# A change to a kernel

A Trainium2 kernel in Tile. Each change is traced through the code before it is run; then its result is given, and at the end why.

## The inputs

From the reference program:

~~~python
D_MODEL = 2048
BATCH = 1
SEQ = 256
DEPTH = 1
DEC_BATCH = 8
DEC_SEQ = 8
PAST_LEN = 2048
PAGE_SIZE = 128
MIX_WIDTH = D_MODEL
RET_HEADS = 4
RET_DK = MIX_WIDTH // (4 * RET_HEADS)
RET_DV = 2 * RET_DK
RET_CHUNK = 128
NSA_HEADS = 8
NSA_KV_HEADS = 2
NSA_HD = MIX_WIDTH // (2 * NSA_HEADS)
NSA_GROUP = NSA_HEADS // NSA_KV_HEADS
CMP_BLOCK = 32
CMP_STRIDE = 16
CMP_HIDDEN = 2 * NSA_HD
SLC_BLOCK = 64
N_SELECT = 16
WINDOW = 512
NSA_QBLOCK = 32
N_BRANCH = 3
D_FF = ((8 * D_MODEL // 3 + 255) // 256) * 256
ROPE_THETA = 10000.0
LN_EPS = 1e-5
ALPHA = (2.0 * DEPTH) ** 0.25
BETA = (8.0 * DEPTH) ** -0.25
RET_Q = RET_HEADS * RET_DK
RET_V = RET_HEADS * RET_DV
NSA_Q = NSA_HEADS * NSA_HD
NSA_KV = NSA_KV_HEADS * NSA_HD
kernel_name = 'hymba_retnet_nsa_macaron_decoder'
F32 = jnp.float32
_first_inputs = setup_inputs
_narrow_inputs = setup_inputs
~~~

The reference program's inputs, by name, type and shape:

~~~text
x_prompt: float32 [1, 256, 2048]
x_sample: float32 [8, 8, 2048]
state_ret: float32 [1, 8, 4, 128, 256]
cache_nsa_kv: float32 [1, 160, 128, 4, 2, 128]
cache_win: float32 [1, 8, 512, 2, 2, 128]
page_table: int32 [8, 16]
ffn1_w_up: float32 [1, 2048, 11264]
ffn1_w_down: float32 [1, 5632, 2048]
ln1_g: float32 [1, 2048]
ln1_b: float32 [1, 2048]
w_in: float32 [1, 2048, 5656]
w_out: float32 [1, 2048, 2048]
ret_gn_g: float32 [1, 1024]
ret_gn_b: float32 [1, 1024]
cmp_pos_k: float32 [1, 32, 128]
cmp_w1_k: float32 [1, 32, 128, 256]
cmp_w2_k: float32 [1, 256, 128]
cmp_pos_v: float32 [1, 32, 128]
cmp_w1_v: float32 [1, 32, 128, 256]
cmp_w2_v: float32 [1, 256, 128]
ln2_g: float32 [1, 2048]
ln2_b: float32 [1, 2048]
ffn2_w_up: float32 [1, 2048, 11264]
ffn2_w_down: float32 [1, 5632, 2048]
ln3_g: float32 [1, 2048]
ln3_b: float32 [1, 2048]
~~~

## The kernel

This version passes the check below. Parts that the changes do not touch are left out, as marked.

~~~python
import math
import numpy as np
import concourse.bass as bass
import concourse.tile as tile
from concourse import mybir
F32 = mybir.dt.float32
F32R = mybir.dt.float32r
I32 = mybir.dt.int32
AF = mybir.ActivationFunctionType
ALU = mybir.AluOpType
AX = mybir.AxisListType
D = 2048
KT = 16
# ... lines 14 to 34 left out
def host_inputs(x_prompt, x_sample, state_ret, cache_nsa_kv, cache_win, page_table,
# ... lines 36 to 41 left out
    m["xT"] = c(x.T.reshape(KT, 128, NT).transpose(1, 0, 2))
    m["vecs"] = c(np.concatenate([vec_tiles(v[0]) for v in (
# ... lines 44 to 136 left out
class Builder:
    def __init__(self, nc, tc, I, O, sb, ps):
        self.nc, self.tc, self.I, self.O, self.sb, self.ps = nc, tc, I, O, sb, ps
# ... lines 140 to 145 left out
        self.free, self.held = ["x0", "x1", "x2", "x3"], {}
# ... lines 147 to 149 left out
        return self.sb.tile(shape, dt, name=f"{tag}_{self.n}", tag=tag, bufs=bufs)
    def p(self, tag, bufs=1):
# ... lines 152 to 156 left out
    def hold(self):
        while not self.free:
            yield lambda: bool(self.free)
        tag = self.free.pop(0)
        ps = self.p(tag)
        self.held[id(ps)] = tag, ps
        return ps
    def drop(self, ps):
        self.free.append(self.held.pop(id(ps))[0])
# ... lines 166 to 168 left out
    def mm3(self, out, wh, wl, xh, xl, start, stop, us=0.136):
        mm = self.nc.tensor.matmul
        mm(out, wh, xh, start=start, stop=False)
        mm(out, wh, xl, start=False, stop=False)
        mm(out, wl, xh, start=False, stop=stop)
        self.clock += 3 * us
    def split(self, hi, lo, src):
        self.nc.scalar.activation(hi, src, AF.Copy)
        self.nc.vector.tensor_tensor(lo, src, hi.bitcast(F32), op=ALU.subtract)
# ... lines 178 to 181 left out
    def tick(self, limit=2):
        for task in self.ready():
            if task[0] <= self.clock and limit:
                self.step(task)
                limit -= 1
    def step(self, task):
# ... lines 188 to 195 left out
    def until(self, cond):
        while not cond():
            task = min(self.ready(), key=lambda a: a[0])
            self.clock = max(self.clock, task[0])
            self.step(task)
# ... lines 201 to 205 left out
    def wstream(self, aps):
        self.wq, self.n_dma, self.n_split, self.n_used = aps, 0, 0, 0
        self.w_limit, self.ahead = 0, 2
# ... lines 209 to 215 left out
    def w_feed(self):
        while True:
            if self.n_dma < min(self.w_limit, len(self.wq)) and self.n_dma - self.n_split < 4 \
                    and self.n_dma < self.n_used + self.ahead + 4:
                self.w_load()
            elif self.n_split < min(self.n_used + self.ahead, self.n_dma):
# ... lines 222 to 224 left out
    def w_split(self):
        i = self.n_split
        r = self.raws.pop(i)
        hi = self.t([128, 1024], f"wh{i % 3}", F32R)
        lo = self.t([128, 1024], f"wl{i % 3}", F32R)
        self.split(hi, lo, r)
        self.halves[i] = (hi, lo)
        self.n_split += 1
    def w_next(self):
# ... lines 234 to 236 left out
        return self.halves.pop(self.n_used - 1)
    def sweep(self, nkt, rhs, evac, pre=None, order=(0, 1, 2, 3)):
        acc = [None] * 4
        nch = nkt // 2
        for c in range(nch):
# ... lines 242 to 244 left out
            for j in range(4):
                if c == 0:
                    acc[j] = self.p(f"m{j}")
                for k in range(2):
                    kt = 2 * c + k
                    xh, xl = rhs(kt)
                    o = k * 512 + order[j] * 128
                    self.mm3(acc[j][:, :NT], wh[:, o:o + 128], wl[:, o:o + 128], xh, xl, kt == 0, kt == nkt - 1)
# ... lines 253 to 255 left out
    def start(self):
        self.x_rings = [self.sb.ring(4 * KT * NT, name=f"x{k}") for k in range(2)]
        self.xh, self.xl = ([self.x_room(k, [128, NT], F32R) for _ in range(KT)] for k in range(2))
# ... lines 259 to 267 left out
    def x_split(self, q):
        for kt in (2 * q, 2 * q + 1):
            self.split(self.xh[kt], self.xl[kt], self.xraw[q][:, kt % 2])
# ... lines 271 to 275 left out
    def x_rhs(self, kt):
        return self.xh[kt], self.xl[kt]
# ... lines 278 to 282 left out
    def ffn_up(self, pre=None, hook=None):
        nc = self.nc
        self.g = [None] * 8
        for s in range(22):
# ... lines 287 to 298 left out
            yield from self.sweep(KT, self.x_rhs, evac, pre if s == 0 else None, (0, 2, 1, 3))
    def ffn_down(self, coef, hook=None):
        rg = {}
        self.ln_begin(coef, ("x2", "x3"))
        def part(q):
# ... lines 304 to 311 left out
            self.split(hi[:, r:r + 2], lo[:, r:r + 2], self.g[i][:, r:r + 2])
# ... lines 313 to 325 left out
    def ln_begin(self, coef, banks, spawn=True):
        ln = self.t([128, 3, NT], "ln")
        self.acc_d, self.acc_q, self.shift = ln[:, 0], ln[:, 1], ln[:, 2]
        self.d = [None] * KT
# ... lines 330 to 334 left out
    def ln_residual(self, coef):
        nc = self.nc
        for m in range(KT):
            t1 = self.t([128, NT], "t", bufs=NTMP)
            nc.scalar.activation(t1, self.xl[m].bitcast(F32), AF.Copy, scale=coef)
            d = self.x_room(1, [128, NT])
            nc.vector.scalar_tensor_tensor(d, self.xh[m].bitcast(F32), coef, t1, op0=ALU.mult, op1=ALU.add)
            self.d[m] = d
            yield 0.8
    def ln_accumulate(self, m):
# ... lines 345 to 353 left out
        else:
            nc.gpsimd.tensor_tensor(self.acc_d, self.acc_d, self.d[m], op=ALU.add)
            nc.gpsimd.tensor_tensor(self.acc_q, self.acc_q, sq, op=ALU.add)
# ... lines 357 to 359 left out
    def ln_evac(self, sw, j, ps):
# ... lines 361 to 363 left out
        self.nc.vector.tensor_tensor(self.d[m], self.d[m], ps, op=ALU.add)
        if sw:
            self.ln_accumulate(m)
            self.put_aside(m)
        elif j == 3:
            self.spawn(self.ln_shift(), 2.0)
        if sw == 3:
            if j == 0:
                if not self.ln_banks:
                    self.until(lambda: len(self.free) > 1)
                    self.ln_banks = self.free[:2]
                self.ln_sums = [self.p(t) for t in self.ln_banks]
                self.free = [t for t in self.free if t not in self.ln_banks]
            if j != 1:
                self.ln_sum()
    def ln_shift(self):
        nc = self.nc
        s = self.t([128, NT], "t", bufs=NTMP)
        nc.gpsimd.tensor_tensor(s, self.d[0], self.d[1], op=ALU.add)
        nc.gpsimd.tensor_tensor(s, s, self.d[2], op=ALU.add)
        nc.gpsimd.tensor_tensor(s, s, self.d[3], op=ALU.add)
        yield 4.0
        pc = yield from self.hold()
        self.mm(pc[:, :NT], self.ones, s, True, True, 0.54)
        nc.scalar.activation(self.shift, pc[:, :NT], AF.Copy, scale=0.5)
        self.drop(pc)
        yield 1.0
        for m in list(range(4, KT)) + list(range(4)):
            nc.vector.tensor_tensor(self.d[m], self.d[m], self.shift, op=ALU.subtract)
            if m == KT - 1:
                self.ln_shifted = True
            if m < 4:
                self.ln_accumulate(m)
                self.put_aside(m)
            yield 0.8
    def act_table(self, func):
        self.nc.scalar.activation(self.small()[:, 0:1], self.eps[:, 0:1], func)
    def ln_sum(self):
        i = self.ln_n
        for ps, src in zip(self.ln_sums, self.ln_last[i - 1] if i else (self.acc_d, self.acc_q)):
            self.mm(ps[:, :NT], self.ones, src, i == 0, i == 4, 0.54)
        self.ln_n += 1
    def ln_stats(self, eps, ahead=4):
        nc = self.nc
        p1, p2 = self.ln_sums
        while self.ln_n < 5:
            self.ln_sum()
        self.ln_last = []
        self.dl, self.rs = self.acc_d, self.acc_q
        self.free += self.ln_banks
        nc.scalar.activation(self.dl, p1[:, :NT], AF.Copy, scale=0.125)
        sq = self.t([128, NT], "t", bufs=NTMP)
        nc.scalar.activation(sq, p1[:, :NT], AF.Square, scale=0.125)
        var = self.t([128, NT], "t", bufs=NTMP)
        nc.vector.scalar_tensor_tensor(var, p2[:, :NT], 0.125, sq, op0=ALU.mult, op1=ALU.subtract)
        std = self.t([128, NT], "t", bufs=NTMP)
        nc.scalar.activation(std, var, AF.Sqrt, bias=self.eps[:, eps:eps + 1])
        for m in range(ahead):
            d = self.d[m]
            (nc.gpsimd if m else nc.vector).tensor_tensor(d, d, self.dl, op=ALU.subtract)
        self.ln_ahead = ahead
        nc.vector.reciprocal(self.rs, std)
    def ln_scale(self, m, shared=True):
        nc, d = self.nc, self.d[m]
        if m >= self.ln_ahead:
            (nc.gpsimd if shared and m % 3 == 9 else nc.vector).tensor_tensor(d, d, self.dl, op=ALU.subtract)
        (nc.gpsimd if shared and m % 3 else nc.vector).tensor_tensor(d, d, self.rs, op=ALU.mult)
    def ln_affine(self, m, col, y):
        self.nc.scalar.activation(y, self.d[m], AF.Identity, bias=self.vecs[:, col + KT + m:col + KT + m + 1],
                                  scale=self.vecs[:, col + m:col + m + 1])
    def ln_tiles(self, col):
        y = {}
        for step in range(KT + 2):
            if step < KT:
                self.ln_scale(step)
            m = step - 1
            if 0 <= m < KT:
                y[m] = self.t([128, NT], "t", bufs=NTMP)
                self.ln_affine(m, col, y[m])
            m = step - 2
            if m >= 0:
                self.xl[m] = self.x_room(1, [128, NT], F32R)
                self.split(self.xh[m], self.xl[m], y.pop(m))
            yield 1.3
    def constants(self):
        nc = self.nc
        self.ones = self.t([128, 128], "ones")
        nc.vector.memset(self.ones, 1.0 / 256.0)
        self.eps = self.t([128, 2], "eps")
        nc.gpsimd.memset(self.eps[:, 0:1], EPS)
        nc.gpsimd.memset(self.eps[:, 1:2], 4.0 * EPS)
        self.vecs = self.t([128, 120], "vecs")
        nc.sync.dma_start(out=self.vecs, in_=self.I["vecs"])
        self.ident = self.t([128, 128], "ident")
        nc.sync.dma_start(out=self.ident, in_=self.I["ident"])
        self.pts = self.t([1, 128], "pts", I32)
        nc.sync.dma_start(out=self.pts, in_=self.I["ptab"])
        self.ptv = self.t([128, 8], "ptv", I32)
        nc.sync.dma_start(out=self.ptv, in_=self.I["ptabv"])
        self.cpos = self.t([128, 2, 32], "cpos")
        nc.sync.dma_start(out=self.cpos, in_=self.I["cpos"])
        self.cw2 = []
        for n in "kv":
            w = self.t([128, 2, 128], f"cw2{n}")
            nc.sync.dma_start(out=w, in_=self.I["cw2" + n])
            self.cw2.append(w)
        self.posc = self.t([128, 4], "posc")
    def table(self, name, names, tag):
        n = sum(names.values())
        tl = self.t([128, 2048], tag)
        self.nc.sync.dma_start(out=tl[:, :n], in_=self.I[name])
        o = 0
        for k, w in names.items():
            setattr(self, "k_" + k, tl[:, o:o + w])
            o += w
    def chunks(self, name):
        a = self.I[name]
        return [a[i] for i in range(a.shape[0])]
    def pages(self, outs, name, b, j):
        a = b * 16 + j
        _, at = self.nc.values_load_multi_w_load_instructions(
            self.pts[0:1, a:a + len(outs)], engines=(mybir.EngineType.SP,), min_val=0, max_val=159,
            skip_runtime_bounds_check_because="a page table holds pages of the pool")
        for out, v in zip(outs, at):
            self.nc.sync.dma_start(out=out, in_=self.I[name][bass.ds(v, 1)].rearrange("o p f -> (o p) f"))
    def value_rows(self):
        nc = self.nc
        f = self.t([128, NT], "t", bufs=NTMP)
        nc.vector.tensor_copy(f[:, 0:8], self.ptv)
        nc.vector.tensor_scalar(f[:, 8:16], f[:, 0:8], 32.0, None, op0=ALU.mult)
        self.vrow = self.t([128, 8, 4], "vrow", I32)
        for c in range(4):
            nc.vector.tensor_scalar(self.vrow[:, :, c], f[:, 8:16], self.k_roff[:, c:c + 1], None, op0=ALU.add)
            yield 0.5
    def positions(self):
        nc = self.nc
        acc = self.sums[:, 0:512].rearrange("p (k f) -> p k f", k=2)
        raw = {0: self.cw_load(0, 0)}
        for n in range(16):
            yield 9.0
            kind, i = divmod(n, 8)
            if n < 15:
                raw[n + 1] = self.cw_load((n + 1) // 8, (n + 1) % 8)
            r = raw.pop(n)
            for k in range(4):
# ... lines 509 to 512 left out
                else:
                    nc.vector.scalar_tensor_tensor(acc[:, kind], w, pos, acc[:, kind], op0=ALU.mult, op1=ALU.add)
# ... lines 515 to 518 left out
        nc.scalar.activation(self.posc, ps[:, 0:8:2], AF.Copy, scale=256.0)
# ... lines 520 to 524 left out
    def cw_split(self, i, r):
        if self.cw[i] is None:
            self.cw[i] = self.t([128, 2, 1024], f"G{i}", F32R)
        self.split(self.cw[i][:, 0], self.cw[i][:, 1], r)
    def cw_sum(self, out, r):
        a = r.rearrange("p (s h f) -> p s h f", s=2, h=2)
        self.nc.gpsimd.tensor_tensor(out.rearrange("p (s f) -> p s f", s=2), a[:, :, 0], a[:, :, 1], op=ALU.add)
    def sums_room(self, i):
        return self.sums[:, 512 * i:512 * i + 512] if i < 4 else self.work[:, 512 * (i % 2):512 * (i % 2) + 512]
    def cs_split(self, i, r):
# ... lines 535 to 537 left out
        self.split(*self.cs[i], r)
# ... lines 539 to 549 left out
    def cx_split(self, n):
# ... lines 551 to 553 left out
        at, src = 0, []
        for room in self.rooms[pair % 2]:
            for x in room:
                x = x.rearrange("p (g r s c) -> p r g s c", r=2, s=16, c=8)[:, :, :, s]
                c = slice(at, at + 8 * x.shape[2])
                self.nc.gpsimd.tensor_tensor(both[:, c].rearrange("p (g c) -> p g c", c=8), x[:, 0], x[:, 1], op=ALU.add)
                src.append((x, c))
                at = c.stop
        for x, c in src:
            view = lambda t: t[:, 0:2, c].rearrange("p t (g c) -> p t g c", c=8)
            self.split(view(hi), view(lo), x)
        self.split(hi[:, 2], lo[:, 2], both)
    def compress(self):
        raw = {}
        for n in range(128):
            pair, s = divmod(n, 16)
            if n == 0:
                self.rr_rest()
            if n < 126:
                self.cx_split(n + 2)
                self.rows_split = n == 125
            p, k = divmod(n - 13, 16)
            if 0 <= p < 6 and k < 8:
                self.cx_load(2 * p + 4 + k // 4, 4 * (k % 4), 4 * (k % 4) + 4)
            if n == 2:
                self.cx_load(3, 8, 16)
            if n in (0, 1, 3, 5, 7, 9):
                i = n // 2 + 3 if n else 2
                room = self.sums_room(i)
                if i > 5:
                    self.cw_sum(room, self.chunk[:, 1024 * (i % 2):1024 * (i % 2) + 1024])
                self.cs_split(i, room)
            if n in (32, 40):
                raw[n // 8 - 4] = self.cw_load(1, n // 8 - 4)
            if s == 0:
                banks = {6: ("x0", "m0", "m3"), 7: ("x2", "x3", "x1")}
                acc = [self.p(t) for t in banks.get(pair, ("x2", "x3", "m1") if pair % 2 else ("x0", "x1", "m0"))]
                if pair == 7:
                    self.free = ["x0"]
            i, s2 = divmod(s, 2)
            hi, lo = self.cx_ring(n)
            for t in range(3):
                for f in range(2):
                    if t < 2:
                        o = (2 * s2 + 1 - t) * 256 + 128 * f
                        wh, wl = (self.cw[i][:, k, o:o + 128] for k in range(2))
                    else:
                        o = s2 * 256 + 128 * f
                        wh, wl = (self.cs[i][k][:, o:o + 128] for k in range(2))
                    self.mm3(acc[t][:, 256 * f:256 * f + 256], wh, wl, hi[:, t], lo[:, t], s == 0 and f == 0,
                             s == 15 and f == 1, 0.11)
                yield
            i, step = divmod(n - 49, 3)
            if 0 <= i < 8 and step == 0:
                r = raw.pop(i)
                self.cw_sum(self.vsum, r)
                self.cw_split(i, r)
                if i < 6:
                    raw[i + 2] = self.cw_load(1, i + 2)
            elif 0 <= i < 8 and step == 1:
                self.cs_split(i, self.vsum)
            if s == 15:
                self.posts += 1
                self.spawn(self.cpost(pair, acc), 0.3 if pair < 7 else 10.0)
            if n == 112:
                self.w_limit, self.ahead = len(self.wq), 0
                self.w_feed()
                self.x_back(range(0, 12, 2))
                self.x_back([14], self.chunk[:, 0:640].rearrange("p (k t) -> p k t", k=2))
            elif n == 117:
                self.spawn(self.x_scale())
            elif n in (118, 123):
                self.ahead += 1
                self.w_feed()
        self.compressed = True
    def x_back(self, tiles, room=None):
        for m in tiles:
            d = self.x_room(0, [128, 2, NT]) if room is None else room
            self.nc.sync.dma_start(out=d, in_=self.x_aside[:, m:m + 2])
            self.d[m:m + 2] = d[:, 0], d[:, 1]
    def gelu(self, hs, u, wait=0.0):
        nc = self.nc
        nc.vector.tensor_scalar(u, u, 0.044715, 1.0, op0=ALU.mult, op1=ALU.add)
        nc.vector.tensor_tensor(u, u, hs, op=ALU.mult)
        yield wait
        nc.scalar.activation(u, u, AF.Tanh, scale=math.sqrt(2.0 / math.pi))
        yield wait
        nc.vector.scalar_tensor_tensor(u, u, 1.0, hs, op0=ALU.add, op1=ALU.mult)
    def cpost(self, pair, acc):
        nc = self.nc
        kind, b = pair // 4, 2 * (pair % 4)
        work = self.work if pair < 7 else self.t([128, 1024], "r0")
        y, u = work[:, 0:512], work[:, 512:1024]
        w2 = self.cw2[kind]
        po = (yield from self.hold()) if pair == 7 else self.p("m2")
        rows = y.rearrange("p (m r v) -> p r m v", r=2, v=2)
        two = lambda a: a.rearrange("p (m v) -> p m v", v=2)
        for f in range(2):
            q, p, c = (a[:, 256 * f:256 * f + 256] for a in acc)
            nc.scalar.activation(u[:, 0:256], q, AF.Copy)
            yield 1.0
            nc.vector.tensor_tensor(rows[:, 1, 0:127], two(p[:, 0:254]), two(u[:, 2:256]), op=ALU.add)
            nc.scalar.activation(rows[:, 1, 127:128], two(p[:, 254:256]), AF.Copy)
            yield 0.6
            nc.vector.tensor_tensor(u[:, 0:256], p, u[:, 0:256], op=ALU.add)
            nc.vector.tensor_tensor(rows[:, 0], two(c), two(u[:, 0:256]), op=ALU.subtract)
            if pair == 7 and f:
                self.free += ["x2", "x3", "x1"]
            yield 1.5
            pc = self.posc[:, 2 * kind + f:2 * kind + f + 1]
            nc.scalar.activation(u, y, AF.Square, bias=pc)
            nc.scalar.activation(y, y, AF.Identity, bias=pc)
            yield 1.5
            yield from self.gelu(y, u, 1.5)
            yield 2.5
            if kind == 0:
                self.mm(po, w2[:, f], u, f == 0, f == 1, 0.86)
            else:
                for k in range(4):
                    g = u[:, 256 * (k // 2):256 * (k // 2) + 256].rearrange("p (n v) -> p n v", v=2)[:, :, k % 2]
                    self.mm(po[:, 128 * k:128 * k + 128], g, w2[:, f], f == 0 and k == 0, f == 1 and k == 3, 0.22)
        if kind == 0:
            nc.scalar.activation(y.rearrange("p (b v n) -> p b n v", b=2, v=2),
                                 po.rearrange("p (b n v) -> p b n v", b=2, v=2), AF.Copy, scale=0.5)
        else:
            nc.scalar.activation(y, po, AF.Copy, scale=0.5)
        if pair == 7:
            self.drop(po)
        nc.gpsimd.dma_start(out=self.c_aside[:, kind, 256 * b:256 * b + 512], in_=y)
        self.posts -= 1
        if pair == 7:
            self.kc, self.vc = (self.t([128, 8, 256], f"K{k}") for k in range(2))
            for k, t in enumerate((self.kc, self.vc)):
                nc.gpsimd.dma_start(out=t.rearrange("p b c -> p (b c)"), in_=self.c_aside[:, k])
            self.kc = self.kc.rearrange("p b (v n) -> p b v n", v=2)
    def rope(self, ps, dst, scale=None):
        nc = self.nc
        sw = self.t([128, NT], "t", bufs=NTMP)
        sc = 1.0 if scale is None else scale
        nc.scalar.activation(sw[0:64], ps[64:128], AF.Copy, scale=sc)
        nc.scalar.activation(sw[64:128], ps[0:64], AF.Copy, scale=sc)
        nc.vector.scalar_tensor_tensor(dst, ps, sc, self.k_ct, op0=ALU.mult, op1=ALU.mult)
        nc.gpsimd.tensor_tensor(sw, sw, self.k_st, op=ALU.mult)
        nc.gpsimd.tensor_tensor(dst, dst, sw, op=ALU.add)
# ... lines 698 to 727 left out
    def w_in_nsa(self):
# ... lines 729 to 766 left out
        def pre(c):
            self.until(lambda: self.x_done >= min(KT, 2 * c + 4))
            if c == 5:
                self.spawn(self.value_rows())
        yield from self.sweep(KT, self.x_rhs, evac_cmp, pre)
        self.spawn(self.prompt_compress(), 1.0)
        yield from self.sweep(KT, self.x_rhs, evac_q(0))
        yield from self.sweep(KT, self.x_rhs, evac_q(1))
# ... lines 775 to 777 left out
        yield from self.sweep(KT, self.x_rhs, evac_slc)
        yield from self.sweep(KT, self.x_rhs, evac_win)
# ... lines 780 to 783 left out
    def gates(self):
        nc = self.nc
        ps = self.p("m0")[:, :NT]
        for c in range(2):
            wh, wl = self.w_next()
            for k in range(8):
                kt = 8 * c + k
                xh, xl = self.x_rhs(kt)
                self.mm3(ps, wh[:, 128 * k:128 * k + 128], wl[:, 128 * k:128 * k + 128], xh, xl, kt == 0, kt == 15)
                if k % 2:
                    yield
        nc.scalar.activation(self.sig, ps, AF.Sigmoid)
        self.spawn(self.gate_rows(), 2.0)
    def gate_rows(self):
        nc = self.nc
        pt = yield from self.hold()
        for i in range(3):
            n = 128 if i < 2 else 64
            nc.tensor.transpose(pt[:n, 128 * i:128 * i + 128], self.sig[:, 128 * i:128 * i + n], self.ident)
        self.clock += 0.33
        nc.scalar.activation(self.gnat, pt[:, 0:256].rearrange("p (q c) -> p q c", q=2)[:, :, 104:128], AF.Copy)
        gs = self.t([128, NT], "t", bufs=NTMP)
        nc.gpsimd.memset(gs[:, 0:24], 0.0)
        nc.vector.tensor_copy(gs[:64, 0:24], pt[:64, 360:384])
        self.drop(pt)
        yield 2.0
        po = yield from self.hold()
        for g in range(4):
            self.mm(po[:, 32 * g:32 * g + 24], self.k_selt[:, 128 * g:128 * g + 128], gs[:, 0:24], True, True, 0.43)
        tm = self.t([128, NT], "t", bufs=NTMP)
        hm = self.k_hm
        for g in range(4):
            nc.vector.tensor_tensor(tm[:, 24 * g:24 * g + 24], po[:, 32 * g:32 * g + 24], hm, op=ALU.mult)
        self.drop(po)
        self.gates_done = True
        nc.vector.tensor_reduce(self.grow, tm[:, 0:96].rearrange("p (g h r) -> p g r h", g=4, h=8),
                                axis=AX.X, op=ALU.add)
    def v_natural(self):
        nc = self.nc
        yield lambda: self.a_count == 4
        src = self.vst + [self.vwt[:, 0], self.vwt[:, 1]]
        for tt in range(3):
            n = 128 if tt < 2 else 64
            pt = yield from self.hold()
            for c in range(4):
                nc.tensor.transpose(pt[:n, 128 * c:128 * c + 128], src[c][:, 128 * tt:128 * tt + n], self.ident)
            self.clock += 0.44
            if tt < 2:
                nc.scalar.activation(self.vnat[:, tt].rearrange("p c d -> p (c d)"), pt, AF.Copy)
            else:
                nc.scalar.activation(self.vnew[0:64].rearrange("p c d -> p (c d)"), pt[0:64, 0:256], AF.Copy)
                nc.vector.tensor_copy(self.vnew[64:128].rearrange("p c d -> p (c d)"), pt[0:64, 256:512])
            self.drop(pt)
            yield 1.5
        self.vn_done = True
    def prompt_compress(self):
        nc = self.nc
        wk = self.vn[:, 1536:1920]
        stage = self.t([128, 2, 1024], "G6")
        def load(n):
            raw = stage[:, n % 2]
            nc.sync.dma_start(out=raw, in_=self.I["cw1" + "kv"[n // 8]][n % 8])
            return raw
        raws = [load(0), load(1)]
        yield 7.0
        for kind in range(2):
            ph = yield from self.hold()
            for i in range(8):
                raw = raws.pop(0)
                for s2 in range(2):
                    s = 2 * i + s2
                    for r in range(2):
                        j = (2 * s + r) % 4
                        o = (s2 * 2 + r) * 256
                        at = 640 * kind + 16 * r + s
                        self.mm(ph[32 * j:32 * j + 32, 0:256], self.kvt[:, at:at + 497:16],
                                raw[:, o:o + 256], s < 2, s >= 14, 0.127)
                if 8 * kind + i < 14:
                    raws.append(load(8 * kind + i + 2))
                yield 2.8
            h4 = wk[:, 0:256]
            nc.scalar.activation(h4, ph[:, 0:256], AF.Copy)
            self.drop(ph)
            yield 1.0
            pf = yield from self.hold()
            for f in range(2):
                self.mm(pf[:, 32 * f:32 * f + 32], h4[:, 128 * f:128 * f + 128], self.k_sum4, True, True, 0.43)
            hs, u = wk[:, 256:320], wk[:, 320:384]
            for f in range(2):
                pc = self.posc[:, 2 * kind + f:2 * kind + f + 1]
                nc.scalar.activation(hs[:, 32 * f:32 * f + 32], pf[:, 32 * f:32 * f + 32], AF.Identity, bias=pc)
                nc.scalar.activation(u[:, 32 * f:32 * f + 32], pf[:, 32 * f:32 * f + 32], AF.Square, bias=pc)
            self.drop(pf)
            yield from self.gelu(hs, u)
            yield 3.0
            po = yield from self.hold()
            w2 = self.cw2[kind]
            if kind == 0:
                for f in range(2):
                    self.mm(po[:, 0:32], w2[:, f], u[:, 32 * f:32 * f + 32], f == 0, f == 1, 0.43)
                for v in range(2):
                    nc.scalar.activation(self.kcp(v), po[:, 0:32], AF.Copy, scale=0.5)
            else:
                for f in range(2):
                    self.mm(po[0:32, 0:128], u[:, 32 * f:32 * f + 32], w2[:, f], f == 0, f == 1, 0.22)
                nc.scalar.activation(self.vcp[0:32], po[0:32, 0:128], AF.Copy, scale=0.5)
            self.drop(po)
            yield 1.0
        self.pc_done = True
    def small(self):
        return self.t([128, 8], "sc", bufs=16)
    def coltile(self, ps, c, lhs, rhs, start, stop, us):
        for j in range(4):
            self.mm(ps[32 * j:32 * j + 32, c], lhs(j), rhs(j // 2, j % 2), start, stop, us)
    def softmax(self, s, sc, gate, after=(0.0, 0.0)):
        nc = self.nc
        nc.vector.tensor_reduce(sc[:, 1:2], s, axis=AX.X, op=ALU.max, negate=True)
        yield after[0]
        nc.scalar.activation(s, s, AF.Exp, bias=sc[:, 1:2], accum_out=sc[:, 2:3])
        yield after[1]
        nc.vector.reciprocal(sc[:, 0:1], sc[:, 2:3])
        if gate is not None:
            nc.vector.tensor_tensor(sc[:, 0:1], sc[:, 0:1], gate, op=ALU.mult)
    def kv_load(self, g, i):
        nc = self.nc
        if self.a_count == 4 and "K1" not in self.ring:
            self.ring[:0] = ["K1", "r1"]
        tl = self.t([128, 2048], self.ring[0])
        self.ring.append(self.ring.pop(0))
# ... lines 913 to 932 left out
    def select(self):
# ... lines 934 to 939 left out
        for g in range(4):
# ... lines 941 to 946 left out
            nc.vector.scalar_tensor_tensor(s, px[:, :128], SCALE, self.k_cs, op0=ALU.mult, op1=ALU.add)
# ... lines 948 to 956 left out
            nc.vector.tensor_reduce(pc[:, 128:160], pc[:, :128].rearrange("p (j h i) -> p j i h", j=4, h=4),
                                    axis=AX.X, op=ALU.add)
# ... lines 959 to 967 left out
            nc.scalar.activation(self.oc[:, g], px[:, 128:256], AF.Copy, scale=self.grow[:, g, 0:1])
# ... lines 969 to 983 left out
            nc.vector.tensor_tensor(r0, r0, r1, op=ALU.add)
            yield 0.8
            nc.vector.tensor_reduce(a[:, 32:62], r0, axis=AX.X, op=ALU.add)
# ... lines 987 to 990 left out
    def sample(self):
# ... lines 992 to 997 left out
        def feed():
            while len(kvq) < len(self.ring) - 1 and order:
                g, i = order.pop(0)
# ... lines 1001 to 1004 left out
        def take():
            self.kv_tags.pop(0)
            return kvq.pop(0)[0]
        feed()
        n_pt = 0
        for g in range(4):
# ... lines 1011 to 1024 left out
            add = nc.vector.scalar_tensor_tensor
            add(sw[:, 0:8], px[:, 0:8], SCALE, self.k_wm, op0=ALU.mult, op1=ALU.add)
            nc.scalar.activation(sw[:, 8:512], px[:, 8:512], AF.Copy, scale=SCALE)
            self.drop(px)
            def new_rows(keys, dst):
                pn = yield from self.hold()
                self.coltile(pn, slice(0, 16), q, lambda b, v: keys(v)[:, gs], True, True, 0.07)
                add(dst, pn[:, 0:16], SCALE, self.k_mn, op0=ALU.mult, op1=ALU.add)
                self.drop(pn)
            for c in range(4):
# ... lines 1035 to 1044 left out
                add(s[:, 512 * c:512 * c + 512].rearrange("p (k r) -> p k r", r=64),
                    px.rearrange("p (k r) -> p k r", r=64), SCALE,
                    self.bm[:, g, 8 * c:8 * c + 8].rearrange("p (k o) -> p k o", o=1).broadcast_to([128, 8, 64]),
                    op0=ALU.mult, op1=ALU.add)
# ... lines 1049 to 1074 left out
            def values(c, vt):
                n, pt = 1 if c == 5 else 4, pts.pop(c)
# ... lines 1077 to 1101 left out
            def last(g=g, po=po, o=o, scw=scw, scs=scs, values=values):
# ... lines 1103 to 1106 left out
                add(o, po[:, 0:128], scw[:, 0:1], self.oc[:, g], op0=ALU.mult, op1=ALU.add)
                add(o, po[:, 128:256], scs[:, 0:1], o, op0=ALU.mult, op1=ALU.add)
                nc.vector.tensor_tensor(o, o, po[:, 256:384], op=ALU.add)
# ... lines 1110 to 1122 left out
    def w_in_ret(self):
# ... lines 1124 to 1153 left out
        yield from self.sweep(KT, self.x_rhs, evac_q)
        yield from self.sweep(KT, self.x_rhs, evac_k)
        self.until(lambda: "r1" in self.ring)
        self.ring.remove("r1")
        yield from self.sweep(KT, self.x_rhs, evac_v(0))
        yield from self.sweep(KT, self.x_rhs, evac_v(1))
        self.rv_all = True
        yield from self.sweep(KT, self.x_rhs, evac_g(0))
# ... lines 1162 to 1167 left out
        yield from self.sweep(KT, self.x_rhs, evac_g(1), pre)
# ... lines 1169 to 1199 left out
    def mixed_storage(self):
# ... lines 1201 to 1204 left out
        for h in range(8):
            self.mh[8 + h] = ma[:, h] if h < 6 else mb[:, h - 6]
            self.ml[8 + h] = mb[:, 2 + h] if h < 4 else mc[:, h - 4]
            self.split(self.mh[8 + h], self.ml[8 + h], self.q_of(h))
    def prompt(self, tag):
        nc = self.nc
        add = nc.vector.scalar_tensor_tensor
# ... lines 1212 to 1219 left out
        while self.heads:
            h = self.heads.pop(0)
# ... lines 1222 to 1229 left out
            add(two[0], pa[:, 32:288].rearrange("p (u n) -> p u n", u=2), SCALE, tri, op0=ALU.mult, op1=ALU.add)
            add(cmp, pa[:, 0:320].rearrange("p (u n) -> p u n", n=32)[:, 0:10:9], SCALE, cm[:, :, v],
                op0=ALU.mult, op1=ALU.add)
# ... lines 1233 to 1239 left out
            nc.scalar.activation(two[1][:, :, 0:128], pv[:, :, 0:128], AF.Copy, scale=SCALE)
            add(two[1][:, :, 128:256], pv[:, :, 128:256], SCALE, tri, op0=ALU.mult, op1=ALU.add)
# ... lines 1242 to 1248 left out
            for i, a in enumerate(parts):
                nc.scalar.activation(a, a, AF.Exp, bias=sc[:, i:i + 1], accum_out=sm[:, i:i + 1])
# ... lines 1251 to 1286 left out
    def k_natural(self):
# ... lines 1288 to 1290 left out
        for tt in range(3):
# ... lines 1292 to 1296 left out
            dec = self.vecs[:, 112:116] if tt < 2 else self.vecs[:, 116:120]
            for h in range(4):
                nc.scalar.activation(self.kn[:n, tt, 128 * h:128 * h + 128], pt[:n, 128 * h:128 * h + 128], AF.Copy,
                                     scale=dec[:n, h:h + 1])
# ... lines 1301 to 1307 left out
    def retention(self, heads, slot):
# ... lines 1309 to 1311 left out
        at, qd = w[:, 0:320], w[:, 320:640]
# ... lines 1313 to 1320 left out
        for h in heads:
            sin = self.state_in.pop(h)
# ... lines 1323 to 1360 left out
            nc.vector.scalar_tensor_tensor(st[:, 0:256], s1, math.exp(128.0 * LG[h]), pb[:, 0:256], op0=ALU.mult, op1=ALU.add)
# ... lines 1362 to 1380 left out
    def group_norm(self, h, o, slot):
# ... lines 1382 to 1385 left out
        for e in range(2):
            self.mm(pb[:, 0:NT], self.ones, o[:, e], e == 0, e == 1, 0.54)
        yield 0.5
        for e in range(2):
            nc.vector.tensor_tensor(o[:, e], o[:, e], pb[:, 0:NT], op=ALU.subtract)
        self.drop(pb)
        yield 0.8
        nc.scalar.activation(sq, o, AF.Square)
        yield 0.8
        pb = yield from self.hold()
        for e in range(2):
            self.mm(pb[:, 0:NT], self.ones, sq[:, e], e == 0, e == 1, 0.54)
        yield 0.5
        nc.scalar.activation(std, pb[:, 0:NT], AF.Sqrt, bias=self.eps[:, 0:1])
        self.drop(pb)
        yield 0.5
        nc.vector.reciprocal(std, std)
        for e in range(2):
            nc.vector.tensor_tensor(o[:, e], o[:, e], std, op=ALU.mult)
        yield 2.5
        for e in range(2):
            i = 2 * h + e
            nc.scalar.activation(o[:, e], o[:, e], AF.Identity, bias=self.vecs[:, 104 + i:105 + i], scale=self.vecs[:, 96 + i:97 + i])
        yield 0.5
        for e in range(2):
            i = 2 * h + e
            nc.gpsimd.tensor_tensor(o[:, e], o[:, e], self.gate_of(i), op=ALU.mult)
        for e in range(2):
            i = 2 * h + e
            yield 0.8
            yield lambda: self.d[8 + i] is not None
            self.mh[i], self.ml[i] = self.xh[i], self.xh[8 + i]
            self.split(self.mh[i], self.ml[i], o[:, e])
        self.norm_busy[slot] = False
        self.n_ret -= 1
    def states(self):
        nc = self.nc
        state = [self.state_load(h, ("G4", "K1", "K0", "r1")[h]) for h in range(4)]
        self.km = [self.t([128, 4, 512], f"G{i}") for i in range(2)]
        for b in range(8):
            self.nc.gpsimd.tensor_scalar(self.km[b // 4][:, b % 4], self.kn[:, 2], self.k_own[:, b:b + 1], None, op0=ALU.mult)
            yield 1.0
        for h in range(4):
            if h == 3:
                yield lambda: self.ln2_begun
            sin = state[h]
            for b in range(0, 8, 2):
                pb = yield from self.hold()
                for u in range(2):
                    self.mm(pb[:, 256 * u:256 * u + 256], self.km[b // 4][:, b % 4 + u, 128 * h:128 * h + 128],
                            self.rv2[:, 256 * h:256 * h + 256], True, True, 0.43)
                two = sin[:, b:b + 2].rearrange("p b e -> p (b e)")
                nc.vector.scalar_tensor_tensor(two, two, math.exp(8.0 * LG[h]), pb, op0=ALU.mult, op1=ALU.add)
                self.drop(pb)
                yield 1.5
            nc.sync.dma_start(out=self.O["rss"][h], in_=sin)
    def ln1_task(self):
        yield 3.0
        self.ln_stats(1, 0)
        self.act_table(AF.Tanh)
    def x_scale(self):
        self.spawn(self.x_parts(), 2.0)
        for step in range(KT + 2):
            if step == 10:
                yield lambda: self.posts == self.compressed
                self.x_back([12])
                self.x_came = True
            if step < KT:
                self.ln_scale(step)
            if step > 1:
                self.ln_affine(step - 2, 0, self.d[step - 2])
                self.x_normal = step - 1
            yield 1.0
    def x_parts(self):
        for m in range(KT):
            yield lambda: self.x_normal > m and self.x_came and (self.compressed if m > 11 else self.rows_split)
            self.xh[m], self.xl[m] = (self.x_room(k, [128, NT], F32R) for k in range(2))
            self.split(self.xh[m], self.xl[m], self.d[m])
            self.x_done = m + 1
            yield 0.5
    def down1_hook(self, c):
        splits = {2: 0, 5: 1, 8: 2, 11: 3, 14: 4, 17: 5, 18: 6, 20: 7}
        loads = {0: 0, 1: 1, 3: 2, 6: 3, 9: 4, 12: 5, 15: 6, 17: 7}
        if c in splits:
            i = splits[c]
            r = self.chunk[:, 1024 * (i % 2):1024 * (i % 2) + 1024]
            self.cw_split(i, r)
            if i < 6:
                self.cw_sum(self.sums_room(i), r)
        if c in loads:
            self.cw_load(0, loads[c])
        if c == 0:
            self.rooms = [[[self.x_room(0, [128, 4096])], [self.raw.rearrange("p k f -> p (k f)")]], None]
            self.work = self.x_room(0, [128, 1024])
        if 8 <= c < 16:
            self.cx_load(0, 2 * c - 16, 2 * c - 14)
        if 16 <= c < 20:
            self.cx_load(1, 4 * c - 64, 4 * c - 60)
        if c == 21:
            self.rr = [self.t([128, 2080], t, F32R) for t in ("r0", "r2")]
            self.cs = [None] * 8
            self.first_splits(0)
    def first_splits(self, i):
        self.cx_split(i)
        self.cs_split(i, self.sums_room(i))
    def rr_rest(self):
        self.first_splits(1)
        self.rr.append(self.t([128, 2080], "r1", F32R))
        d = self.t([128, 2080], "r3")
        self.rooms[1] = [[self.x_room(1, [128, 4096])], [d[:, 0:2048], self.sums]]
        last = self.x_room(1, [128, 512], F32R)
        self.vsum = self.x_room(1, [128, 512])
        tails = [t[:, 1536:2048] for t in self.rr]
        self.cs[6:8] = (tails[0], tails[1]), (tails[2], last)
        self.cx_load(3, 0, 8)
        self.cx_load(2, 0, 16)
    def all(self, upto=None):
        nc = self.nc
        names = ("wup1", "wdn1", "win_nsa", "win_gate", "win_ret", "wout", "wup2", "wdn2")
        lists = {n: self.chunks(n) for n in names}
        q = lists["wup1"] + lists["wdn1"] + lists["win_nsa"][:24] + lists["win_gate"] + lists["win_nsa"][24:]
        q = q + lists["win_ret"] + lists["wout"] + lists["wup2"] + lists["wdn2"]
        self.wstream(q)
        self.w_limit = 176 + 88
        self.start()
        self.main(self.ffn_up(self.start_pre, self.window_copy))
        self.cw = [None] * 8
        self.sums, self.chunk = (self.t([128, 2048], f"K{i}") for i in range(2))
        self.spawn(self.positions())
        self.aside = True
        self.x_aside = nc.dram_tensor("x_aside", (128, KT, NT), F32, kind="Internal").ap()
        self.c_aside = nc.dram_tensor("c_aside", (128, 2, 2048), F32, kind="Internal").ap()
        self.main(self.ffn_down(2 * ALPHA, self.down1_hook))
        self.aside = False
        self.spawn(self.ln1_task())
        self.main(self.compress())
        self.nsa_storage()
        self.table("c1", C1, "G5")
        self.main(self.w_in_nsa())
        self.main(self.w_in_ret())
        self.main(self.w_out())
        self.ln_stats(0)
        tiles = self.ln_tiles(32)
        for _ in range(4):
            next(tiles)
        self.ln2_begun = True
        self.drain()
        def pre(c):
            for _ in range(3):
                next(tiles, None)
        self.main(self.ffn_up(pre))
        self.main(self.ffn_down(2 * ALPHA))
        self.drain()
        self.ln_stats(1, 13)
        for step in range(KT + 1):
            if step < KT:
                self.ln_scale(step, False)
            if step:
                m = step - 1
                if m % 6 == 4:
                    nc.vector.tensor_scalar(self.d[m], self.d[m], self.vecs[:, 64 + m:65 + m], self.vecs[:, 80 + m:81 + m],
                                            op0=ALU.mult, op1=ALU.add)
                else:
                    self.ln_affine(m, 64, self.d[m])
                nc.sync.dma_start(out=self.O["y"][:, m], in_=self.d[m])
    def w_out(self):
        def evac(sw):
            def f(j, ps):
                m = 4 * sw + j
                self.nc.vector.tensor_tensor(self.d[m], self.d[m], ps, op=ALU.add)
            return f
        for sw in range(4):
            yield from self.sweep(8, lambda kt: (self.mh[8 + kt], self.ml[8 + kt]), evac(sw))
        self.until(lambda: self.n_ret == 0)
        self.spawn(self.states())
        for sw in range(4):
            yield from self.sweep(8, lambda kt: (self.mh[kt], self.ml[kt]), lambda j, ps: self.ln_evac(sw, j, ps))
def outputs():
    return {"y": (128, KT, NT), "rsp": (128, 4, 256), "rss": (4, 128, 8, 256), "kvo": (12, 128, NT), "wold": (8, 504, 512)}
def results(r):
    y = r["y"].transpose(2, 1, 0).reshape(NT, D)
    kv = r["kvo"].reshape(6, 2, 128, NT)
    pk = kv[:, :, :, :256].transpose(3, 0, 1, 2)
    sk = kv[:, :, :, 256:].reshape(6, 2, 128, 8, 8).transpose(3, 4, 0, 1, 2)
    c = np.ascontiguousarray
    win = np.concatenate([r["wold"].reshape(8, 504, 2, 2, 128), sk[:, :, 4:]], axis=1)
    return (c(y[None, :256]), c(y[256:].reshape(8, 8, D)),
            c(r["rsp"].transpose(1, 0, 2)[None, None]),
            c(r["rss"].transpose(2, 0, 1, 3)[None]),
            c(pk[None, None, :, :4]), c(sk[None, :, :, :4]),
            c(pk[None, None, :, 4:]), c(win[None]))
def build(nc, tc, I, O, upto=None):
    with tc.tile_pool(name="sb", bufs=1) as sb, \
            tc.tile_pool(name="ps", bufs=1, space=bass.MemoryType.PSUM) as ps, tc.manual_schedule():
        Builder(nc, tc, I, O, sb, ps).all(upto)
def kernel(**inputs):
    import concourse.bacc as bacc
    from concourse.bass_utils import run_bass_kernel_spmd
    arrays = host_inputs(**{k: np.asarray(v) for k, v in inputs.items()})
    nc = bacc.Bacc("TRN2", target_bir_lowering=False, num_devices=1)
    I = {k: nc.dram_tensor(k, a.shape, mybir.dt.from_np(a.dtype), kind="ExternalInput").ap() for k, a in arrays.items()}
    O = {k: nc.dram_tensor(k, s, F32, kind="ExternalOutput").ap() for k, s in outputs().items()}
    with tile.TileContext(nc) as tc:
        build(nc, tc, I, O)
    return results(run_bass_kernel_spmd(nc, [arrays], core_ids=[0]).results[0])
~~~

## The check

Each version is built for the chip and then run in the instruction-level simulator with its race detector on. The run must end, and the outputs must be finite and agree with the reference within bounds. A version can fail by a data race, a semaphore race, a deadlock, NaN or inf, wrong values, a read of memory that it has not written, or a refusal by the build. The simulator fills memory that was never written with NaN and refuses most reads of bytes that still belong to an earlier tile. Tile gives a tile its slot at its first write; tiles of one tag take their slots in the order in which the code first writes them, while other ready work may be reordered; a deadlock over slots is found when the kernel is built. The race detector takes semaphore waits and drains, with what follows from them, as order. Queue order serves between TensorE's matmuls and transposes, except in the row-tile case below; on another engine it does not order a compute instruction's write after an earlier compute instruction's read, whatever the distance. It also counts as data races, when nothing orders them, two engines on one PSUM bank and 32-partition quadrant, reads included; two matmuls from different row tiles of one tiling mode into one bank and quadrant; and two Pool instructions in which different Q7 cores both read or both write the same 16 partitions, the cores being counted from each operand's start partition. A wait on an engine's compute instruction covers its earlier compute instructions. Most reads of SBUF or PSUM bytes last written under another tensor's name are refused, padding included.

## Change 1, to the kernel above

~~~diff
--- before.py
+++ after.py
@@ -623,7 +623,7 @@
             elif n == 117:
                 self.spawn(self.x_scale())
             elif n in (118, 123):
-                self.ahead += 1
+                self.ahead += 2
                 self.w_feed()
         self.compressed = True
     def x_back(self, tiles, room=None):
@@ -845,7 +845,7 @@
             nc.sync.dma_start(out=raw, in_=self.I["cw1" + "kv"[n // 8]][n % 8])
             return raw
         raws = [load(0), load(1)]
-        yield 7.0
+        yield 5.0
         for kind in range(2):
             ph = yield from self.hold()
             for i in range(8):
~~~

### Trace

1. Hunk 1, in `compress`: at n=118 and n=123 `self.ahead` grows by 2 instead of 1, followed by `w_feed()`. It touches the weight raws, the tags `wh0..2` and `wl0..2` ([128,1024] F32R), and the order of ScalarE and VectorE splits.
 Hunk 2, in `prompt_compress`: the pause after the first two stage loads falls from 7.0 to 5.0 clock units. It touches the emission point of `hold()` and of the matmuls on `self.kvt` and `stage` (tag G6).

2. Counter values before n=112. `all` sets `w_limit = 176 + 88` = 264. The up projection runs 22 sweeps of KT/2 = 8 chunks, 176 in all, and 88 chunks follow for the down projection. The compress phase starts with n_used = 264, and since nothing above the limit may be loaded, n_dma = n_split = 264.

3. n=112: `self.w_limit, self.ahead = len(self.wq), 0`, then `w_feed()`. The load condition is n_dma - n_split < 4 and n_dma < 264+0+4, so chunks 264..267 are loaded and n_dma = 268. The split condition is n_split < min(264+0, 268), which is false. No split is made. This is unchanged.

4. n=118: ahead is now 2 (was 1). Split condition: 264 < min(266, 268), so chunk 264 goes to `wh0`/`wl0` (264 % 3 = 0). Loading then allows 268, because 268-265 = 3 < 4 and 268 < 270. Chunk 265 goes to `wh1`/`wl1`, and 269 is loaded. Now n_split = 266 and n_dma = 270. The passing code reaches this depth at n=123, so the only novelty so far is that slot 1 is taken five steps earlier. Whether `cx_ring` keeps anything under those tags stands in left-out lines.

5. n=123: ahead is 4. Split condition: n_split < min(268, n_dma). Chunk 266 goes to `wh2`/`wl2`, loads continue to 271, and then 267 < 268 lets chunk 267 split. 267 % 3 = 0, so `self.t([128, 1024], "wh0", F32R)` is called again while chunk 264 still sits in `halves[264]`.

6. Could there be a second slot for `wh0`? The call `self.t([128, 1024], f"wh{i % 3}", F32R)` passes no bufs, and the pool is opened with `bufs=1`. The three-way ring is made by the tag names themselves, so each tag has one slot. The default of `t` is in a left-out line, but the naming by i % 3 and the original ahead of 2 (two ahead plus the one in use) agree with one slot each.

7. Is chunk 264 read before the split of 267? Its readers are the matmuls of the first sweep in `w_in_nsa`, through `w_next`, and `self.main(self.w_in_nsa())` follows `self.main(self.compress())`. Thus the ScalarE activation that first writes the new `wh0` is emitted at n=123 and needs the old tile's release, which depends on matmuls emitted after n=127.

8. Can those matmuls run while ScalarE is stopped at that activation? TensorE first has compress matmuls n=123..127, which read `hi, lo` from `cx_split` (n+2 up to 127, so pairs for 126 and 127 split at n=124, 125 on ScalarE, behind the stopped activation). The sweep also reads `self.xh[kt]`, and `x_parts` demands `self.compressed if m > 11`, so the splits of tiles 12..15 come later on ScalarE too. The build runs under `manual_schedule()`, so the emitted order stands, and ScalarE's queue is strict FIFO by the Trainium skill's page on PSUM. The chain is closed: activation 267 waits for matmuls of 264, TensorE waits for ScalarE splits behind that activation.

9. Might a reordering rescue it? Even with the activation moved later, the same state persists in the sweep: ahead stays 4, and no printed line resets it. Every split i+3 would be emitted before the reads of chunk i are, and the cycle at n=123 is already met first.

10. Hunk 2. The pause only shifts when the task is next stepped. The two loads were issued before it, and the matmuls read `raw` from `stage`, a dependency that Tile tracks. The PSUM bank comes through `hold()`, which yields while `self.free` is empty. `self.kvt` is written by the evac of the compress sweep, and `prompt_compress` is spawned after that sweep has returned, so the writes stand ahead of the reads in code order. That place closes.

11. Weighing: the certain fault is slot `wh0` being asked for by chunk 267 while chunk 264 has its readers still to come. It holds on every run and is expected to surface as a slot deadlock while the kernel is built. An alternative, a refused read of chunk 264's overwritten bytes, would need the slot to be granted without the release. The forecast is a deadlock.

Verdict before the run: it deadlocks (chance of passing: 3 in 100).

### Result

The version deadlocked.

~~~text
DeadlockException: Deadlock detected!
Tile wh0_1048_13389 (needed by I-13391, InstActivation from kernel.py::176) is waiting for a slot of tag 'wh0' of pool 'sb' (bufs=1); all of that tag's slots are held by wh0_1037_13190.
If the tiles on a line above must be live at the same time, raise bufs= for their tag or give some of them another tag.
  line 1588, in kernel: with tile.TileContext(nc) as tc:
~~~

## Trying a fix

Steps 5 and 7 found this fault: I-13391 at kernel.py::176 is chunk 267's ScalarE split, its tile wh0_1048_13389 waiting on chunk 264's wh0_1037_13190. A repair must cap `self.ahead` at 2, also for the sweeps (step 9); the early raise at n=118 can stay.

~~~diff
--- before.py
+++ after.py
@@ -624,5 +624,5 @@
                 self.spawn(self.x_scale())
             elif n in (118, 123):
-                self.ahead += 2
+                self.ahead = 2
                 self.w_feed()
         self.compressed = True
~~~

At n=118 chunks 264 and 265 split into slots 0 and 1; at n=123 the split bound stays 266, so neither 266 nor 267 is asked for. The sweeps start with the former depth of 2. ScalarE reached I-13391, so the earlier split into `wh1` did get its slot. The shorter pause of 5.0 was never reached by the scheduler and may hide a second fault in left-out lines; that is the smaller weight. Chance of passing: 86 in 100.

The patched version passed the check.

The run confirms the cap at 2 and, together with it, the pause of 5.0, which no run tested alone; the patched version was not run on a chip. The patch cures the fault for the check. The early split of chunk 265 at n=118 stays; the second raise is given up, and at n=123 `w_feed()` has nothing to load or split. No other printed line raises `self.ahead`. The word "must" in the try was too strong: the message itself offers more `bufs` or another tag, and neither was tried.

## Why change 1 failed

The rule is one live tile per slot of a tag: three tags with `bufs=1` hold three chunks. It comes from `f"wh{i % 3}"` in `w_split`. Before the change, `self.ahead += 1` stopped at 2, so only chunks 264 and 265 were split before the sweep whose matmuls read and release them.

On a chip. The build stops while the instructions are being ordered, so no program exists and nothing reaches a chip.

The trace in hindsight. The forecast of a deadlock was right. Step 5 decided it, and steps 7 and 8 closed the cycle, but two details of step 8 are wrong. The matmuls of n=123 are emitted before that step's `w_feed()`, so of the compress matmuls only those of n=124 to 127 come after the blocked activation. The x tiles 12 to 15 are read by chunks 270 and 271 and not by chunk 264, which needs tiles 0 and 1. `x_parts` holds those two back until `rows_split` is set at n=125, so their splits also come after n=123 and the cycle stands.

Recounted: n_dma is 268 at n=112; n_dma 270 and n_split 266 after n=118; n_split 268 and n_dma 272 after n=123 in the failing version. Step 2's n_used of 264 rests partly on the left-out body of `w_next`, and step 6 inferred one slot; the message's `bufs=1` settles the latter. Step 8's reading of `manual_schedule()` was an inference that the result supports.

Step 4's doubt about slot 1 is answered as far as the check goes: the patched version splits chunk 265 at n=118 and passes. Step 10's writer of `self.kvt` sits in left-out lines; the pause of 5.0 passed together with the patch. Step 9's variant was not run.

To carry over. When a change deepens a prefetch over tags rotated by index, find for each new tile the earlier tile whose slot it takes, which with `bufs=1` is the previous tile of the same tag. Then see whether the last reader of that earlier tile can run while the engine that first writes the new tile stands blocked. Check this before the first consumer and also while the consumers run.
